# Pool-engine token gathers and result scatters of the expert loop: deeper lookahead, later waits for scatters, wider block tables

A Trainium2 kernel in raw Bass, reviewed for correctness before it was run.

## The reference

~~~python
import jax, jax.numpy as jnp
from jax import lax
import numpy as np
D_MODEL = 1024
BATCH = 1
SEQ = 1024
DEPTH = 1
N_META = 16
HEAD_DIM = 64
ATTN_HEADS = 8
ATTN_WIDTH = ATTN_HEADS * HEAD_DIM
CONV_WIDTH = D_MODEL - ATTN_WIDTH
CONV_GROUPS = CONV_WIDTH // HEAD_DIM
CONV_K = 3
BLOCK_Q = 128
N_EXPERT_GROUPS = 4
EXPERTS_PER_GROUP = 8
N_EXPERTS = N_EXPERT_GROUPS * EXPERTS_PER_GROUP
TOP_K = 2
D_EXPERT = 512
EXPERT_BLOCK = 128
EPS = 1e-6
MASK_VALUE = -1e30
SPLIT_SIZES = (ATTN_WIDTH, ATTN_WIDTH, ATTN_WIDTH, ATTN_HEADS, CONV_WIDTH, CONV_WIDTH, CONV_WIDTH)
PROJ_COLS = sum(SPLIT_SIZES)
SPLIT_POINTS = tuple(int(p) for p in np.cumsum(SPLIT_SIZES)[:-1])
kernel_name = "hymba_fox_shortconv_hiermoe_block"
def rms_norm(x, g):
    xf = x.astype(jnp.float32)
    y = xf * lax.rsqrt(jnp.mean(xf * xf, axis=-1, keepdims=True) + EPS)
    return (y * g.astype(jnp.float32)).astype(x.dtype)
def forgetting_attention(q, k, v, log_f):
    Bsz, T, H, Dh = q.shape
    pad = (-T) % BLOCK_Q
    pw = ((0, 0), (pad, 0), (0, 0), (0, 0))
    q = jnp.pad(q, pw)
    k = jnp.pad(k, pw)
    v = jnp.pad(v, pw)
    log_f = jnp.pad(log_f, ((0, 0), (pad, 0), (0, 0)))
    Tp = T + pad
    nb = Tp // BLOCK_Q
    cum = jnp.cumsum(log_f, axis=1)
    cum_k = cum.transpose(0, 2, 1)
    k_pos = jnp.arange(Tp)
    k_valid = k_pos >= pad
    qb = q.reshape(Bsz, nb, BLOCK_Q, H, Dh).transpose(1, 0, 3, 2, 4)
    cq = cum.reshape(Bsz, nb, BLOCK_Q, H).transpose(1, 0, 3, 2)
    scale = Dh ** -0.5
    def block(args):
        i, qi, ci = args
        s = jnp.einsum('bhqd,bkhd->bhqk', qi, k).astype(jnp.float32) * scale
        s = s + ci[..., None] - cum_k[:, :, None, :]
        q_pos = i * BLOCK_Q + jnp.arange(BLOCK_Q)
        allowed = (k_pos[None, :] <= q_pos[:, None]) & k_valid[None, :]
        s = jnp.where(allowed, s, MASK_VALUE)
        p = jax.nn.softmax(s, axis=-1)
        return jnp.einsum('bhqk,bkhd->bqhd', p.astype(v.dtype), v)
    out = lax.map(block, (jnp.arange(nb), qb, cq))
    out = out.transpose(1, 0, 2, 3, 4).reshape(Bsz, Tp, H, Dh)
    return out[:, pad:]
def short_conv_mixer(b_gate, c_gate, hc, conv_w):
    u = c_gate * hc
    ch = u.shape[-1]
    y = lax.conv_general_dilated(
        u, conv_w[:, None, :].astype(u.dtype), window_strides=(1,),
        padding=[(CONV_K - 1, 0)], dimension_numbers=('NWC', 'WIO', 'NWC'),
        feature_group_count=ch)
    return b_gate * y
def hierarchical_moe(u, w_rg, b_rg, w_re, b_re, w_gate, w_up, w_down):
    Bsz, T, D = u.shape
    N = Bsz * T
    xt = u.reshape(N, D)
    g_prob = jax.nn.softmax((xt @ w_rg).astype(jnp.float32) + b_rg.astype(jnp.float32), axis=-1)
    g_p, g_idx = lax.top_k(g_prob, 1)
    e_logits = ((xt @ w_re).astype(jnp.float32) + b_re.astype(jnp.float32)).reshape(
        N, N_EXPERT_GROUPS, EXPERTS_PER_GROUP)
    e_logits = jnp.take_along_axis(e_logits, g_idx[:, :, None], axis=1)[:, 0]
    e_prob = jax.nn.softmax(e_logits, axis=-1)
    e_p, e_idx = lax.top_k(e_prob, TOP_K)
    gates = g_p * e_p / jnp.sum(e_p, axis=-1, keepdims=True)
    expert_ids = g_idx * EXPERTS_PER_GROUP + e_idx
    A = N * TOP_K
    flat_e = expert_ids.reshape(A)
    flat_tok = jnp.repeat(jnp.arange(N, dtype=jnp.int32), TOP_K)
    flat_w = gates.reshape(A)
    order = jnp.argsort(flat_e)
    se, stok, sw = flat_e[order], flat_tok[order], flat_w[order]
    counts = jnp.bincount(flat_e, length=N_EXPERTS)
    padded = (counts + EXPERT_BLOCK - 1) // EXPERT_BLOCK * EXPERT_BLOCK
    pad_end = jnp.cumsum(padded)
    pad_start = pad_end - padded
    start = jnp.cumsum(counts) - counts
    dest = pad_start[se] + jnp.arange(A) - start[se]
    n_blocks = -(-A // EXPERT_BLOCK) + N_EXPERTS
    R = n_blocks * EXPERT_BLOCK
    buf_tok = jnp.zeros((R,), jnp.int32).at[dest].set(stok)
    buf_w = jnp.zeros((R,), jnp.float32).at[dest].set(sw)
    block_e = jnp.minimum(
        jnp.searchsorted(pad_end, jnp.arange(n_blocks) * EXPERT_BLOCK, side='right'),
        N_EXPERTS - 1)
    xs = xt[buf_tok].reshape(n_blocks, EXPERT_BLOCK, D)
    def expert_block(args):
        xb, e = args
        hdn = jax.nn.silu(xb @ w_gate[e]) * (xb @ w_up[e])
        return hdn @ w_down[e]
    ys = lax.map(expert_block, (xs, block_e)).reshape(R, D)
    out = jax.ops.segment_sum(ys * buf_w[:, None].astype(ys.dtype), buf_tok, num_segments=N)
    return out.reshape(Bsz, T, D)
def hybrid_layer(h, g_mix, w_in, b_forget, q_norm_g, k_norm_g, conv_w, attn_out_g,
                 conv_out_g, w_out, g_ffn, w_rg, b_rg, w_re, b_re, w_gate, w_up, w_down):
    Bsz, T, _ = h.shape
    u = rms_norm(h, g_mix)
    proj = u @ w_in
    q, k, v, f_logit, b_gate, c_gate, hc = jnp.split(proj, SPLIT_POINTS, axis=-1)
    q = rms_norm(q.reshape(Bsz, T, ATTN_HEADS, HEAD_DIM), q_norm_g)
    k = rms_norm(k.reshape(Bsz, T, ATTN_HEADS, HEAD_DIM), k_norm_g)
    v = v.reshape(Bsz, T, ATTN_HEADS, HEAD_DIM)
    log_f = jax.nn.log_sigmoid(f_logit.astype(jnp.float32) + b_forget.astype(jnp.float32))
    attn = forgetting_attention(q, k, v, log_f)
    attn = rms_norm(attn, attn_out_g.reshape(ATTN_HEADS, HEAD_DIM)).reshape(Bsz, T, ATTN_WIDTH)
    conv = short_conv_mixer(b_gate, c_gate, hc, conv_w)
    conv = rms_norm(conv.reshape(Bsz, T, CONV_GROUPS, HEAD_DIM),
                    conv_out_g.reshape(CONV_GROUPS, HEAD_DIM)).reshape(Bsz, T, CONV_WIDTH)
    h = h + jnp.concatenate([attn, conv], axis=-1) @ w_out
    h = h + hierarchical_moe(rms_norm(h, g_ffn), w_rg, b_rg, w_re, b_re, w_gate, w_up, w_down)
    return h
def setup_inputs(seed: int = 0) -> dict:
    key = jax.random.key(seed)
    ks = jax.random.split(key, 20)
    def nrm(k, shape, scale):
        return jax.random.normal(k, shape, jnp.float32) * scale
    return {
        "x": nrm(ks[0], (BATCH, SEQ, D_MODEL), 1.0),
        "meta_tokens": nrm(ks[1], (N_META, D_MODEL), 1.0),
        "norm_mix_g": 1.0 + nrm(ks[2], (DEPTH, D_MODEL), 0.02),
        "w_in": nrm(ks[3], (DEPTH, D_MODEL, PROJ_COLS), D_MODEL ** -0.5),
        "b_forget": jax.random.uniform(ks[4], (DEPTH, ATTN_HEADS), jnp.float32, 1.0, 5.0),
        "q_norm_g": 1.0 + nrm(ks[5], (DEPTH, HEAD_DIM), 0.02),
        "k_norm_g": 1.0 + nrm(ks[6], (DEPTH, HEAD_DIM), 0.02),
        "conv_w": nrm(ks[7], (DEPTH, CONV_K, CONV_WIDTH), CONV_K ** -0.5),
        "attn_out_g": 1.0 + nrm(ks[8], (DEPTH, ATTN_WIDTH), 0.02),
        "conv_out_g": 1.0 + nrm(ks[9], (DEPTH, CONV_WIDTH), 0.02),
        "w_out": nrm(ks[10], (DEPTH, D_MODEL, D_MODEL), D_MODEL ** -0.5),
        "norm_ffn_g": 1.0 + nrm(ks[11], (DEPTH, D_MODEL), 0.02),
        "w_router_group": nrm(ks[12], (DEPTH, D_MODEL, N_EXPERT_GROUPS), D_MODEL ** -0.5),
        "b_router_group": nrm(ks[13], (DEPTH, N_EXPERT_GROUPS), 0.01),
        "w_router_expert": nrm(ks[14], (DEPTH, D_MODEL, N_EXPERTS), D_MODEL ** -0.5),
        "b_router_expert": nrm(ks[15], (DEPTH, N_EXPERTS), 0.01),
        "w_gate": nrm(ks[16], (DEPTH, N_EXPERTS, D_MODEL, D_EXPERT), D_MODEL ** -0.5),
        "w_up": nrm(ks[17], (DEPTH, N_EXPERTS, D_MODEL, D_EXPERT), D_MODEL ** -0.5),
        "w_down": nrm(ks[18], (DEPTH, N_EXPERTS, D_EXPERT, D_MODEL), D_EXPERT ** -0.5),
    }
def reference(x, meta_tokens, norm_mix_g, w_in, b_forget, q_norm_g, k_norm_g, conv_w,
              attn_out_g, conv_out_g, w_out, norm_ffn_g, w_router_group, b_router_group,
              w_router_expert, b_router_expert, w_gate, w_up, w_down):
    Bsz = x.shape[0]
    meta = jnp.broadcast_to(meta_tokens[None].astype(x.dtype), (Bsz, N_META, D_MODEL))
    h = jnp.concatenate([meta, x], axis=1)
    for layer in range(DEPTH):
        h = hybrid_layer(
            h, norm_mix_g[layer], w_in[layer], b_forget[layer], q_norm_g[layer],
            k_norm_g[layer], conv_w[layer], attn_out_g[layer], conv_out_g[layer],
            w_out[layer], norm_ffn_g[layer], w_router_group[layer], b_router_group[layer],
            w_router_expert[layer], b_router_expert[layer], w_gate[layer], w_up[layer],
            w_down[layer])
    return h[:, N_META:]
_drawn_inputs = setup_inputs
def setup_inputs(seed=0):
    import zlib
    import numpy as np
    out = dict(_drawn_inputs(seed))
    spreads = {}
    factors = {'q_norm_g': 3.452,
     'k_norm_g': 3.147,
     'attn_out_g': 3.227,
     'conv_out_g': 3.105,
     'norm_ffn_g': 2.898,
     'b_router_group': 6.689,
     'b_router_expert': 5.342}
    for name, (base, spread) in spreads.items():
        noise = np.random.default_rng([zlib.crc32(name.encode()), seed]).standard_normal(out[name].shape)
        drawn = base * np.exp(spread * noise) if base else spread * noise
        out[name] = __import__('jax').numpy.asarray(drawn.astype(out[name].dtype))
    for name, factor in factors.items():
        out[name] = (out[name] * factor).astype(out[name].dtype)
    return out
~~~

## The kernel before

This version passed the check below.

Parts that the change does not touch are left out, as marked.

~~~python
import concourse.bass as bass
from concourse import mybir
from contextlib import ExitStack
F32 = mybir.dt.float32
BF16 = mybir.dt.bfloat16
I32 = mybir.dt.int32
U32 = mybir.dt.uint32
F32R = mybir.dt.float32r
ALU = mybir.AluOpType
ACT = mybir.ActivationFunctionType
AX = mybir.AxisListType
P = 128
D = 1024
KT = D // P
T = 1024
NT = T // P
META = 16
KEYS = T + META
KPAD = KEYS + META
H = 8
HD = 64
AW = H * HD
CW = D - AW
CT = CW // P
AUG = HD + 2
NG = 4
NE = 32
EG = NE // NG
F = 512
FT = F // P
EPS = 1e-6
NEG = -1e30
MAX_OVER = 2 * T // P - 1
COLS = NE + MAX_OVER + 3
NOWHERE = 1 << 20
VC = (AW + H) // 2
COL_V, COL_F = 2 * AW, 3 * AW
COL_B = 3 * AW + H
COL_C, COL_H = COL_B + CW, COL_B + 2 * CW
BASE = 16512
class Plan:
    def __init__(self, nc, at, end):
        self.nc, self.at, self.end = nc, at, end
    def __call__(self, name, shape, dt=F32):
        n = 1
        for s in shape[1:]:
            n *= s
        size = n * (2 if dt == BF16 else 4)
        t = self.nc.alloc_sbuf_tensor_at(name, list(shape), dt, offset=self.at)
        self.at += -(-size // 32) * 32
        assert self.at <= self.end, (name, self.at, self.end)
        return t
EXTRA = {2: "N", 3: "M", 4: "W", 6: "U", 7: "L"}
def ring_jobs():
    jobs = [("T", NT)] + [("T", t) for t in range(NT)]
    for c in range(CT):
        jobs += [("C", c), ("H", c), ("B", c)]
        if c:
            jobs.append(("R", c - 1))
    jobs += [("V", NT), ("V", 0), ("R", CT - 1)] + [("V", t) for t in range(1, NT)]
    jobs.append(("CUM", 0))
    toks = [NT] + list(range(NT))
    jobs += [("K", NT), ("K", 0)]
    for n in range(1, len(toks)):
        jobs.append(("KT", toks[n - 1]))
        jobs.append(("K", toks[n + 1]) if n + 1 < len(toks) else ("Q", 0))
    jobs += [("KT", NT - 1), ("Q", 1)]
    for t in range(NT):
        jobs.append(("QT", t))
        if t + 2 < NT:
            jobs.append(("Q", t + 2))
    for i in range(NT):
        for h in range(H):
            jobs.append(("S", i, h))
            if i and h in EXTRA:
                jobs.append((EXTRA[h], i - 1))
    jobs += [(k, NT - 1) for k in ("N", "M", "W", "U", "L")]
    jobs += [("LT", 0), ("RANK", 0), ("TABLE", 0)]
    return jobs
JOBS = ring_jobs()
TURN = {job: n for n, job in enumerate(JOBS)}
def side(job):
    return TURN[job] % 2
def uses(job):
    return TURN[job] // 2 + 1
def groups(i):
    blocks = list(range(i + 2))
    n = -(-len(blocks) // 4)
    if n == 1 and len(blocks) > 2:
        n = 2
    cuts = [len(blocks) * g // n for g in range(n + 1)]
    return [blocks[a:b] for a, b in zip(cuts, cuts[1:])]
GROUPS = {}
for _i in range(NT):
    for _h in range(H):
        for _g in range(len(groups(_i))):
            GROUPS[(_i, _h, _g)] = len(GROUPS)
def build(nc, x, meta, g_mix, w_in, b_forget, gq, gk, conv_w, g_attn, g_conv, w_out, g_ffn,
          w_rg, b_rg, w_re, b_re, w_gate, w_up, w_down, out):
    ctx = ExitStack()
    with ctx:
        def sem(name):
            return ctx.enter_context(nc.semaphore(name))
        top = BASE + 212800
        small = Plan(nc, BASE, BASE + 20000)
        ident = small("ident", [P, P])
        identb = small("identb", [P, P], BF16)
        maskb = small("maskb", [P, P + META], BF16)
        tri = small("tri", [P, P])
        tris = small("tris", [P, P])
        ones = small("ones", [P, P])
        blockones = small("blockones", [P, P])
        iota128 = small("iota128", [P, P])
        sel = small("sel", [H, CT, P])
        l2 = small("l2", [P, H])
        l2T = small("l2T", [H, P])
        wr = small("wr", [P, KT, NG + NE])
        gmixT = small("gmixT", [P, KT])
        gattnT = small("gattnT", [P, CT])
        gconvT = small("gconvT", [P, CT])
        convwT = small("convwT", [P, 3, CT])
        bf_b = small("bf_b", [P, H])
        gqk_b = small("gqk_b", [P, 2, HD])
        br_c = small("br_c", [NG + NE, 1])
        stat = small("stat", [P, 2, H])
        ms = small("ms", [P, 4])
        negmax = small("negmax", [P, 2])
        rowsum = small("rowsum", [P, 2, H])
        lT = small("lT", [P, T])
        logits = small("logits", [P, NT, NG + NE])
        tokcode = small("tokcode", [P, NT])
        gates = small("gates", [P, 2, NT])
        eps_b = small("eps_b", [P, 1])
        one_b = small("one_b", [P, 1])
        gtab = small("gtab", [P, COLS], I32)
        stab = small("stab", [P, COLS], I32)
        bexp = small("bexp", [P, COLS], I32)
        last_pair = small("last_pair", [P, 1], I32)
        idxg = small("idxg", [P, 2], I32)
        idxs = small("idxs", [P, 2], I32)
        A0 = small.at
        p = Plan(nc, A0, top)
        uT = p("uT", [P, KT, KEYS])
        ring_at = p.at
        win = p("win", [P, 3, KT, AW + H])
        conv = p("conv", [P, CT, T])
        v_at = p.at
        v = p("v", [P, NT + 1, AW])
        qT_at = p.at
        qT = p("qT", [P, H, T])
        kT = p("kT", [P, H, KPAD])
        kn_at = p.at
        c_ = Plan(nc, qT_at, kn_at)
        xin = c_("xin", [P, 2, D])
        hn = c_("hn", [P, 2, D])
        sqj = c_("sqj", [P, D])
        csb = c_("csb", [P, T + 2])
        uc = c_("uc", [P, T + 2])
        ysq = c_("ysq", [P, T])
        rsb = c_("rsb", [P, T])
        m_ = Plan(nc, kn_at, top)
        kn = m_("kn", [P, 2, H, AUG])
        qn = m_("qn", [P, 2, H, AUG])
        fz = m_("fz", [P, NT + 1, H])
        fe = m_("fe", [P, NT + 1, H])
        lf = m_("lf", [P, NT + 1, H])
        facc = m_("facc", [P, NT + 1, H])
        cum = m_("cum", [P, NT + 1, H])
        sq = m_("sq", [P, AW])
        xr = Plan(nc, kn_at, top)("xr", [P, D])
        a_ = Plan(nc, A0, ring_at)
        probs = a_("probs", [P, 2, KPAD])
        pT = a_("pT", [P, 2, (NT + 1) * P])
        ot = a_("ot", [P, AW])
        rsa = a_("rsa", [P, AW])
        asq = a_("asq", [P, AW])
        aT = a_("aT", [P, CT, P])
        u2T = a_("u2T", [P, KT, P])
        r_ = Plan(nc, ring_at, v_at - 4 * CT * T)
        wo = r_("wo", [P, KT, D])
        h1b = r_("h1b", [P, D])
        u2 = r_("u2", [P, D])
        gffn_b = r_("gffn_b", [P, D])
        u2sq = r_("u2sq", [P, D])
        q_ = Plan(nc, A0, ring_at)
        one0 = q_("one0", [P, NT, NE])
        one1 = q_("one1", [P, NT, NE])
        both = q_("both", [P, NT, NE])
        prev = q_("prev", [P, NT + 1, NE])
        ranks = q_("ranks", [P, NT, NE])
        el = q_("el", [P, NT, NE])
        et = q_("et", [P, NT, NE])
        cmp7 = q_("cmp7", [P, NE, 8])
        t256 = q_("t256", [P, 16, 16])
        oc = Plan(nc, ring_at, v_at)
        rowhot = oc("rowhot", [P, 2 * NT, P])
        colhot = oc("colhot", [P, 2 * NT, COLS])
        over = oc("over", [P, 2, NE])
        nover = oc("nover", [P, NE])
        cnt = oc("cnt", [P, NE])
        bcmp = oc("bcmp", [P, MAX_OVER + 3, NE])
        r8 = [oc(f"r8_{n}", [P, 2, NT]) for n in range(10)]
        r4 = [oc(f"r4_{n}", [P, NT, NG]) for n in range(2)]
        tabf = [oc(f"tabf_{n}", [P, COLS]) for n in range(3)]
        iotag = oc("iotag", [P, NG])
        w_ = Plan(nc, v_at, top)
        wg = w_("wg", [P, 2, KT, F])
        wu = w_("wu", [P, 2, KT, F])
        wd = w_("wd", [P, 2, FT, D])
        raw = {"g": wg, "u": wu, "d": wd}
        f_ = Plan(nc, A0, v_at - 4 * (2 * 2 * D))
        sil = f_("sil", [P, F])
        hid = f_("hid", [P, F])
        xh = f_("xh", [P, KT, P], F32R)
        xl = f_("xl", [P, KT, P], F32R)
        hh = f_("hh", [P, FT, P], F32R)
        hl = f_("hl", [P, FT, P], F32R)
        wh = f_("wh", [P, 2, KT, F], F32R)
        wl = f_("wl", [P, 2, KT, F], F32R)
        e_ = Plan(nc, v_at - 4 * (2 * 2 * D), v_at)
        xg = e_("xg", [P, 2, D])
        yb = e_("yb", [P, 2, D])
        l_ = Plan(nc, v_at, top)
        h1t = l_("h1t", [P, NT, D])
        y0 = l_("y0", [P, NT, D])
        y1 = l_("y1", [P, NT, D])
        ps = ctx.enter_context(nc.psum_tensor("ps", [P, 8, 512], F32))
        OB = 7
        NH = H * NT
        ONE_BANK = NH - H - 1
        def pt_bank(n, no):
            return 6 if no % 2 == 0 or n >= ONE_BANK else 2
        big = ps[:, :, :].rearrange("p b n -> p (b n)")
        def buf(job, width, rows=P):
            at = 3 * 512 * side(job)
            return big[0:rows, at:at + width]
        dram_u2 = nc.dram_tensor("u2_rows", [T, D], F32).ap()
        dram_h1 = nc.dram_tensor("h1_rows", [T, D], F32).ap()
        ys = nc.dram_tensor("expert_rows", [2 * T, D], F32).ap()
        made = [sem("ring_made_0"), sem("ring_made_1")]
        used = [sem("ring_used_0"), sem("ring_used_1")]
        consts = sem("consts")
        gmix_in = sem("gmix_in")
        params = sem("params")
        x_in = [sem("x_in_0"), sem("x_in_1")]
        win_in = [sem(f"win_in_{s}") for s in range(3)]
        rs_ready = sem("rs_ready")
        hn_ready = sem("hn_ready")
        act_step = sem("act_step")
        dve_step = sem("dve_step")
        pool_step = sem("pool_step")
        ysq_ready = sem("ysq_ready")
        rsb_ready = sem("rsb_ready")
        conv_done = sem("conv_done")
        f_ready = sem("f_ready")
        fe_ready = sem("fe_ready")
        lf_ready = sem("lf_ready")
        sq_ready = sem("sq_ready")
        ss_ready = sem("ss_ready")
        rk_ready = sem("rk_ready")
        kn_ready = sem("kn_ready")
        max_ready = sem("max_ready")
        pt_made = sem("pt_made")
        pt_out = [sem("pt_out_even"), sem("pt_out_odd")]
        pv_done = sem("pv_done")
        o_taken = sem("o_taken")
        asq_ready = sem("asq_ready")
        l2_ready = sem("l2_ready")
        rsa_ready = sem("rsa_ready")
        aT_ready = sem("aT_ready")
        wo_ready = sem("wo_ready")
        wo_in = sem("wo_in")
        xr_in = sem("xr_in")
        u2rs_ready = sem("u2rs_ready")
        u2_ready = sem("u2_ready")
        rows_out = sem("u2_rows_out")
        h1_out = sem("h1_rows_out")
        gexp_ready = sem("gexp_ready")
        route_ready = sem("route_ready")
        gate_ask = sem("gate_ask")
        gate_exp = sem("gate_exp")
        wg_in = [sem("wg_in_0"), sem("wg_in_1")]
        wu_in = [sem("wu_in_0"), sem("wu_in_1")]
        wd_in = [sem("wd_in_0"), sem("wd_in_1")]
        xg_in = [sem("xg_in_0"), sem("xg_in_1")]
        x_turned = sem("x_turned")
        xh_ready = sem("xh_ready")
        xl_ready = sem("xl_ready")
        w_high = {m: sem(f"high_parts_{m}") for m in "gud"}
        w_low = {m: sem(f"low_parts_{m}") for m in "gud"}
        w_used = sem("halves_used")
        sil_ready = sem("sil_ready")
        hid_ready = sem("hid_ready")
        hid_turned = sem("hid_turned")
        hh_ready = sem("hh_ready")
        hl_ready = sem("hl_ready")
        y_taken = sem("y_taken")
        ys_out = [sem("ys_out_0"), sem("ys_out_1")]
        idx_ready = sem("idx_ready")
        pool_pass = sem("pool_pass")
        yb_free = sem("yb_free")
        all_out = sem("all_expert_rows_out")
        y_in = [sem(f"y_in_{t}") for t in range(NT)]
        fin_ready = sem("fin_ready")
        fin_out = sem("fin_out")
        def wait_made(eng, job):
            eng.wait_ge(made[side(job)], uses(job))
        def wait_used(eng, job):
            eng.wait_ge(used[side(job)], uses(job))
        toks = [NT] + list(range(NT))
        def rows(t):
            return META if t == NT else P
        def u_cols(t):
            return (0, META) if t == NT else (META + P * t, META + P * (t + 1))
        w_in_sems = {"g": wg_in, "u": wu_in, "d": wd_in}
        def used_after(m, b):
# ... lines 317 to 327 left out
        NPAR = 12
# ... lines 329 to 339 left out
        def _(sp):
# ... lines 341 to 349 left out
                if u >= 3:
                    wait_made(sp, ("B", u - 3))
                if u < CT:
                    for n, col in enumerate((COL_B, COL_C, COL_H)):
                        sp.dma_start(win[:, s, :, P * n:P * (n + 1)],
                                     w_in_k[:, :, col + P * u:col + P * (u + 1)]).then_inc(win_in[s], 16)
                else:
                    col = (COL_V, AW, 0)[u - CT]
                    n = AW + H if col == COL_V else AW
                    sp.dma_start(win[:, s, :, 0:n], w_in_k[:, :, col:col + n]).then_inc(win_in[s], 16)
            load_x(0)
            load_x(1)
            sp.dma_start(gmixT[:, :], g_mix.rearrange("(k p) -> p k", p=P),
                         allow_slow_non_contiguous=True).then_inc(gmix_in, 16)
            load_x(2)
            load_chunk(0)
            for n in range(3, NT + 1):
                load_x(n)
            load_chunk(1)
            load_chunk(2)
            for u in range(3, CT + 3):
                load_chunk(u)
            wait_made(sp, ("Q", NT - 1))
            sp.dma_start(wo[:, :, :], w_out.rearrange("(k p) c -> p k c", p=P)).then_inc(wo_in, 16)
            sp.dma_start(gffn_b[:, :], g_ffn.partition_broadcast(P)).then_inc(wo_in, 16)
            for i in range(NT):
                if i:
                    wait_used(sp, ("W", i - 1))
                sp.dma_start(xr[:, :], x[P * i:P * (i + 1), :]).then_inc(xr_in, 16)
            sp.wait_ge(pv_done, NH)
            def load_expert(e, s):
                sp.dma_start(wg[:, s, :, :], w_gate[e].rearrange("(k p) f -> p k f", p=P)).then_inc(wg_in[s], 16)
                sp.dma_start(wu[:, s, :, :], w_up[e].rearrange("(k p) f -> p k f", p=P)).then_inc(wu_in[s], 16)
                sp.dma_start(wd[:, s, :, :], w_down[e].rearrange("(k p) f -> p k f", p=P)).then_inc(wd_in[s], 16)
            load_expert(0, 0)
            wait_used(sp, ("W", NT - 1))
            load_expert(1, 1)
            sp.wait_ge(route_ready, 1)
            last = sp.value_load(last_pair[0:1, 0:1], min_val=NE - 2, max_val=NE + MAX_OVER - 1)
            with sp.Fori(2, last + 2, 2) as i:
                for s in range(2):
                    e = sp.value_load(bexp[0:1, bass.ds(i + s, 1)], min_val=0, max_val=NE - 1)
                    for m, src in (("g", w_gate), ("u", w_up), ("d", w_down)):
                        sp.wait_ge(w_low[m], 2 * (i + s) - 2)
                        sp.dma_start(raw[m][:, s, :, :], src[bass.ds(e, 1)].rearrange("o (k p) f -> p (o k) f", p=P)
                                     ).then_inc(w_in_sems[m][s], 16)
            sp.wait_ge(all_out, 1)
            for t in range(NT):
                for dst, src in ((h1t, dram_h1[P * t:P * (t + 1), :]), (y0, ys[P * t:P * (t + 1), :]),
                                 (y1, ys[T + P * t:T + P * (t + 1), :])):
                    sp.dma_start(dst[:, t, :], src).then_inc(y_in[t], 16)
        @block.gpsimd
        def _(pool):
            count = [0]
            def then(ins):
                count[0] += 1
                ins.then_inc(pool_step, 1)
                pool.wait_ge(pool_step, count[0])
            for tile_, value in ((ident, 0.0), (identb, 0.0), (maskb, 0.0), (tri, 1.0), (tris, 1.0),
                                 (ones, 1.0), (sel, 0.0), (eps_b, EPS), (one_b, 1.0), (blockones, 0.0), (lf, 0.0), (fz, 0.0), (kn, 1.0), (qn, 1.0)):
                then(nc.gpsimd.memset(tile_[:], value))
            for tile_, op, fill in ((ident, ALU.not_equal, 1.0), (identb, ALU.not_equal, 1.0)):
                then(nc.gpsimd.affine_select(out=tile_[:], in_=tile_[:], compare_op=op, fill=fill, base=0,
                                             pattern=[[-1, P]], channel_multiplier=1))
            then(nc.gpsimd.affine_select(out=maskb[:], in_=maskb[:], compare_op=ALU.is_ge, fill=NEG, base=0,
                                         pattern=[[-1, P + META]], channel_multiplier=1))
            then(nc.gpsimd.affine_select(out=sel[:].rearrange("h c (r d) -> h c r d", r=2),
                                         in_=sel[:].rearrange("h c (r d) -> h c r d", r=2),
                                         compare_op=ALU.not_equal, fill=EPS, base=0,
                                         pattern=[[-2, CT], [-1, 2], [0, HD]], channel_multiplier=1))
            then(nc.gpsimd.affine_select(out=tri[:], in_=tri[:], compare_op=ALU.is_ge, fill=0.0, base=0,
                                         pattern=[[1, P]], channel_multiplier=-1))
            then(nc.gpsimd.affine_select(out=tris[:], in_=tris[:], compare_op=ALU.is_gt, fill=0.0, base=0,
                                         pattern=[[1, P]], channel_multiplier=-1))
            for n in range(2):
                then(nc.gpsimd.memset(blockones[HD * n:HD * (n + 1), HD * n:HD * (n + 1)], 1.0 / HD))
            then(nc.gpsimd.iota(iota128[:], pattern=[[1, P]], base=0, channel_multiplier=0,
                                allow_small_or_imprecise_dtypes=True))
            nc.gpsimd.iota(tokcode[:], pattern=[[P, NT]], base=1, channel_multiplier=1,
                           allow_small_or_imprecise_dtypes=True).then_inc(consts, 1)
            slow = dict(allow_slow_non_contiguous=True)
            pool.dma_start(wr[:, :, 0:NG], w_rg.rearrange("(k p) c -> p k c", p=P), **slow).then_inc(params, 16)
            pool.dma_start(wr[:, :, NG:], w_re.rearrange("(k p) c -> p k c", p=P), **slow).then_inc(params, 16)
            pool.dma_start(gattnT[:, :], g_attn.rearrange("(k p) -> p k", p=P), **slow).then_inc(params, 16)
            pool.dma_start(gconvT[:, :], g_conv.rearrange("(k p) -> p k", p=P), **slow).then_inc(params, 16)
            for n in range(3):
                pool.dma_start(convwT[:, n, :], conv_w[n].rearrange("(k p) -> p k", p=P),
                               **slow).then_inc(params, 16)
            pool.dma_start(bf_b[:, :], b_forget.partition_broadcast(P)).then_inc(params, 16)
            pool.dma_start(gqk_b[:, 0, :], gq.partition_broadcast(P)).then_inc(params, 16)
            pool.dma_start(gqk_b[:, 1, :], gk.partition_broadcast(P)).then_inc(params, 16)
            pool.dma_start(br_c[0:NG, :], b_rg.unsqueeze(1), **slow).then_inc(params, 16)
            pool.dma_start(br_c[NG:, :], b_re.unsqueeze(1), **slow).then_inc(params, 16)
            pool.wait_ge(conv_done, CT)
            nc.gpsimd.memset(kT[:, :, KEYS:], 0.0).then_inc(consts, 1)
            for i in range(NT):
                wait_used(pool, ("W", i))
                pool.dma_start(dram_h1[P * i:P * (i + 1), :], h1b[:, :]).then_inc(h1_out, 16)
                pool.wait_ge(u2_ready, i + 1)
                pool.dma_start(dram_u2[P * i:P * (i + 1), :], u2[:, :]).then_inc(rows_out, 16)
            nc.gpsimd.memset(xg[:], 0.0).then_inc(pool_step, 1)
            count[0] += 1
            pool.wait_ge(pool_step, count[0])
            pool.wait_ge(rows_out, 16 * NT)
            pool.wait_ge(route_ready, 1)
            last_token, last_row = pool.to_reg(T - 1), pool.to_reg(2 * T - 1)
            for s in range(2):
                nc.gpsimd.tensor_copy(idxg[:, s:s + 1], gtab[:, s:s + 1]).then_inc(idx_ready, 1)
                pool.wait_ge(idx_ready, s + 1)
                nc.gpsimd.indirect_dma_start(
                    out=xg[:, s, :], out_offset=None, in_=dram_u2[:, :],
                    in_offset=bass.IndirectOffsetOnAxis(ap=idxg[:, s:s + 1].bitcast(U32), axis=0),
                    bounds_check=last_token, oob_is_err=False).then_inc(xg_in[s], 16)
                pool.sem_inc(yb_free, 1)
            last = pool.value_load(last_pair[0:1, 0:1], min_val=NE - 2, max_val=NE + MAX_OVER - 1)
            def gather(b, s):
                pool.wait_ge(x_turned, b - 1)
                nc.gpsimd.tensor_copy(idxg[:, s:s + 1], gtab[:, bass.ds(b, 1)]).then_inc(idx_ready, 1)
                pool.wait_ge(idx_ready, 2 * b - 1)
                pool.sem_inc(pool_pass, 1)
                nc.gpsimd.indirect_dma_start(
                    out=xg[:, s, :], out_offset=None, in_=dram_u2[:, :],
                    in_offset=bass.IndirectOffsetOnAxis(ap=idxg[:, s:s + 1].bitcast(U32), axis=0),
                    bounds_check=last_token, oob_is_err=False).then_inc(xg_in[s], 16)
            def scatter(b, s, n_idx):
                nc.gpsimd.tensor_copy(idxs[:, s:s + 1], stab[:, bass.ds(b, 1)]).then_inc(idx_ready, 1)
                pool.wait_ge(idx_ready, n_idx)
                pool.wait_ge(y_taken, b + 2)
                pool.sem_inc(pool_pass, 1)
                nc.gpsimd.indirect_dma_start(
                    out=ys[:, :], in_=yb[:, s, :], in_offset=None,
                    out_offset=bass.IndirectOffsetOnAxis(ap=idxs[:, s:s + 1].bitcast(U32), axis=0),
                    bounds_check=last_row, oob_is_err=False).then_inc(ys_out[s], 16)
                pool.wait_ge(ys_out[s], 16 * ((b - s) // 2 + 1))
                pool.sem_inc(yb_free, 1)
            with pool.Fori(0, last, 2) as i:
                for s in range(2):
                    gather(i + s + 2, s)
                    scatter(i + s, s, 2 * (i + s) + 4)
            for s in range(2):
                scatter(last + s, s, 2 * last + 3 + s)
            pool.wait_ge(h1_out, 16 * NT)
            pool.sem_inc(all_out, 1)
        @block.tensor
        def _(pe):
            mm = nc.tensor.matmul
            def start(job):
                if uses(job) > 1:
                    pe.wait_ge(used[side(job)], uses(job) - 1)
            def done(job, last):
                last.then_inc(made[side(job)], 1)
            def turn_x(t, n):
                job = ("T", t)
                start(job)
                pe.wait_ge(hn_ready, n + 1)
                r = rows(t)
                for k in range(KT):
                    last = nc.tensor.transpose(buf(job, KT * P)[:, P * k:P * k + r],
                                               hn[0:r, n % 2, P * k:P * (k + 1)], ident[0:r, 0:r])
                done(job, last)
            def wait_chunk(u):
                per = [3 if n < CT else 1 for n in range(CT + 3)]
                pe.wait_ge(win_in[u % 3], 16 * sum(per[n] for n in range(u + 1) if n % 3 == u % 3))
            def channels(kind, c):
                job = (kind, c)
                start(job)
                sect = {"B": 0, "C": 1, "H": 2}[kind]
                n_chunk, size, at = (2, 512, META) if kind == "B" else (3, (T + 2) // 3, META - 2)
                for j in range(n_chunk):
                    for k in range(KT):
                        last = mm(ps[:, 3 * side(job) + j, 0:size], win[:, c % 3, k, P * sect:P * (sect + 1)],
                                  uT[:, k, at + size * j:at + size * (j + 1)], start=(k == 0), stop=(k == KT - 1))
                done(job, last)
            def conv_mean(c):
                job = ("R", c)
                start(job)
                pe.wait_ge(ysq_ready, c + 1)
                for j in range(2):
                    last = mm(ps[:, 3 * side(job) + j, :], blockones[:, :], ysq[:, 512 * j:512 * (j + 1)],
                              start=True, stop=True)
                done(job, last)
            def tokens(job, slot, n_chunk, size):
                t = job[1]
                a, b = u_cols(t)
                start(job)
                for j in range(n_chunk):
                    for k in range(KT):
                        last = mm(ps[0:rows(t), 3 * side(job) + j, 0:size], uT[:, k, a:b],
                                  win[:, slot, k, size * j:size * (j + 1)], start=(k == 0), stop=(k == KT - 1))
                done(job, last)
            def turn_heads(job, n):
                kind, t = job
                start(job)
                pe.wait_ge(kn_ready, n + 1)
                src, at = (kn, toks.index(t)) if kind == "KT" else (qn, t)
                r = rows(t)
                for h in range(H):
                    last = nc.tensor.transpose(buf(job, H * P)[0:AUG, P * h:P * h + r], src[0:r, at % 2, h, :],
                                               ident[0:r, 0:r])
                done(job, last)
            def scores(n):
                i, h = heads[n]
                job = ("S", i, h)
                start(job)
                q = qT[0:AUG, h, P * i:P * (i + 1)]
                b0 = 3 * side(job)
                size = width(i) // banks(i)
                for b in range(banks(i)):
                    diag = b == banks(i) - 1
                    mm(ps[:, b0 + b, 0:size], q, kT[0:AUG, h, size * b:size * (b + 1)], start=True, stop=not diag)
                at = META + P * i - size * b
                done(job, mm(ps[:, b0 + b, at:size], identb[:, :], maskb[:, 0:size - at], start=False, stop=True))
            def turn(n, g):
                no = group_no(n, g)
                if g == 0:
                    wait_used(pe, ("S", *heads[n]))
                if no >= 2:
                    pe.wait_ge(pt_out[no % 2], no // 2)
                if n >= ONE_BANK:
                    pe.wait_ge(pt_out[(no - 1) % 2], (no - 1) // 2 + 1)
                for m, j in enumerate(groups(heads[n][0])[g]):
                    at = max(0, META + P * (j - 1))
                    last = nc.tensor.transpose(ps[:, pt_bank(n, no), P * m:P * (m + 1)],
                                               probs[:, n % 2, at:at + P], ident[:, :])
                last.then_inc(pt_made, 1)
            def times_v(n, part, parts):
                i, h = heads[n]
                gs = groups(i)
                if part == 0 and h == 0 and i:
                    pe.wait_ge(o_taken, i)
                blocks = [(g, j) for g, js in enumerate(gs) for j in js]
                for g, j in blocks[len(blocks) * part // parts:len(blocks) * (part + 1) // parts]:
                    no = group_no(n, g)
                    if j == gs[g][0]:
                        pe.wait_ge(pt_out[no % 2], no // 2 + 1)
                    r, t = (META, NT) if j == 0 else (P, j - 1)
                    a = HD * (h % 2)
                    last = mm(ps[a:a + HD, OB, P * (h // 2):P * (h // 2 + 1)], v[0:r, t, HD * h:HD * (h + 1)],
                              pT[0:r, n % 2, P * j:P * (j + 1)], start=(j == 0), stop=(j == i + 1))
                    if j == i + 1:
                        last.then_inc(pv_done, 1)
            def extra(kind, i):
                job = (kind, i)
                start(job)
                b0 = 3 * side(job)
                if kind == "N":
                    pe.wait_ge(l2_ready, i + 1)
                    last = nc.tensor.transpose(ps[0:H, b0, 0:P], l2[:, :], ident[:, :])
                elif kind == "M":
                    pe.wait_ge(asq_ready, i + 1)
                    wait_used(pe, ("N", i))
                    mm(ps[:, b0, :], blockones[:, :], asq[:, :], start=True, stop=False)
                    for c in range(CT):
                        last = mm(ps[:, b0, P * c:P * (c + 1)], sel[:, c, :], l2T[:, :], start=False,
                                  stop=(c == CT - 1))
                elif kind == "W":
# ... lines 606 to 701 left out
            for m in range(2 * NT):
                last = mm(ps[:, 3 * side(job), 0:COLS], rowhot[:, m, :], colhot[:, m, :],
                          start=(m == 0), stop=(m == 2 * NT - 1))
            done(job, last)
            pe.wait_ge(route_ready, 1)
            final = pe.value_load(last_pair[0:1, 0:1], min_val=NE - 2, max_val=NE + MAX_OVER - 1)
            def turn_tokens(b, s):
                pe.wait_ge(xg_in[s], 16 * ((b - s) // 2 + 1))
                for k in range(KT):
                    last = nc.tensor.transpose(big[:, P * k:P * (k + 1)], xg[:, s, P * k:P * (k + 1)], ident[:, :])
# ... lines 712 to 751 left out
            turn_tokens(1, 1)
            with pe.Fori(0, final, 2) as i:
                for s in range(2):
                    blocks(i + s, s, True)
# ... lines 756 to 759 left out
        def _(act):
            count = [0]
            A = nc.scalar.activation
# ... lines 763 to 886 left out
            nc.scalar.sem_inc(y_taken, 1)
            last = act.value_load(last_pair[0:1, 0:1], min_val=NE - 2, max_val=NE + MAX_OVER - 1)
            def high_x(b):
                act.wait_ge(x_turned, b + 1)
# ... lines 891 to 921 left out
            high_x(1)
            with act.Fori(0, last, 2) as i:
                for s in range(2):
                    blocks(i + s, s, True)
# ... lines 926 to 934 left out
        def _(dve):
            count = [0]
            V = nc.vector
# ... lines 938 to 1171 left out
            NX = COLS - NE
            then(V.tensor_tensor(bcmp[:, 0:NX, :], end.unsqueeze(1).broadcast_to([P, NX, NE]),
                                 bc(iota128[:, 0:NX], [P, NX, NE]), ALU.is_le))
            then(V.tensor_reduce(tabf[0][:, 0:NX], bcmp[:, 0:NX, :], AX.X, ALU.add))
            V.tensor_scalar(bexp[:, NE:], tabf[0][:, 0:NX], float(NE - 1), None, ALU.min)
            V.tensor_copy(bexp[:, 0:NE], iota128[:, 0:NE])
# ... lines 1178 to 1197 left out
            for k in range(2):
                for t in range(NT):
                    m = NT * k + t
                    V.tensor_scalar(rowhot[:, m, :], iota128[:, :], row[:, k, t:t + 1], None, ALU.is_equal)
                    ins = V.tensor_scalar(colhot[:, m, :], iota128[:, 0:COLS], col[:, k, t:t + 1],
                                          code[:, k, t:t + 1], ALU.is_equal, ALU.mult)
            ins.then_inc(gate_ask, 1)
            job = ("TABLE", 0)
            wait_made(dve, job)
            c, pad, hi = (tabf[n][:, :] for n in range(3))
            V.tensor_copy(c, buf(job, COLS)).then_inc(used[side(job)], 1)
            wait_used(dve, job)
            then(V.tensor_scalar(pad, c, 0.5, float(NOWHERE), ALU.is_lt, ALU.mult))
# ... lines 1211 to 1214 left out
            dve.wait_ge(route_ready, 1)
            last = dve.value_load(last_pair[0:1, 0:1], min_val=NE - 2, max_val=NE + MAX_OVER - 1)
            def rest(dst, src, high_part):
                return V.tensor_tensor(dst, src, high_part.bitcast(F32), ALU.subtract)
# ... lines 1219 to 1247 left out
            low_x(1)
            with dve.Fori(0, last, 2) as i:
                for s in range(2):
                    blocks(i + s, s, True)
# ... lines 1252 to 1260 left out
_ORDER = ["x", "meta_tokens", "norm_mix_g", "w_in", "b_forget", "q_norm_g", "k_norm_g", "conv_w", "attn_out_g",
          "conv_out_g", "w_out", "norm_ffn_g", "w_router_group", "b_router_group", "w_router_expert",
          "b_router_expert", "w_gate", "w_up", "w_down"]
def kernel(**inputs):
    import numpy as _np
    import concourse.bacc as _bacc
    from concourse import mybir as _mybir
    from concourse.bass_utils import run_bass_kernel_spmd as _run
    nc = _bacc.Bacc("TRN2", target_bir_lowering=False, num_devices=1)
    arrays, args = {}, []
    for name in _ORDER:
# ... lines 1272 to 1275 left out
        args.append(nc.dram_tensor(f"in_{name}", a.shape, _mybir.dt.from_np(a.dtype), kind="ExternalInput").ap())
    args.append(nc.dram_tensor("out_0", (T, D), F32, kind="ExternalOutput").ap())
# ... lines 1278 to 1281 left out
~~~

## The change

The Pool engine used to wait for each expert block's scatter before it moved on. The new order gathers four blocks ahead of the scatter, and it checks that a scatter has landed only after the next block's scatter is queued, so scatter latency is hidden. The first two blocks move to a prologue and the loop runs from block 2 to block `last + 1`. The block tables gain three columns so that the lookahead past the last real block reads padding, which the bounds check drops.

~~~diff
--- before.py
+++ after.py
@@ -30,9 +30,9 @@
 FT = F // P
 EPS = 1e-6
 NEG = -1e30
 MAX_OVER = 2 * T // P - 1
-COLS = NE + MAX_OVER + 3
+COLS = NE + MAX_OVER + 6
 NOWHERE = 1 << 20
 VC = (AW + H) // 2
 COL_V, COL_F = 2 * AW, 3 * AW
 COL_B = 3 * AW + H
@@ -197,9 +197,9 @@
         colhot = oc("colhot", [P, 2 * NT, COLS])
         over = oc("over", [P, 2, NE])
         nover = oc("nover", [P, NE])
         cnt = oc("cnt", [P, NE])
-        bcmp = oc("bcmp", [P, MAX_OVER + 3, NE])
+        bcmp = oc("bcmp", [P, COLS - NE, NE])
         r8 = [oc(f"r8_{n}", [P, 2, NT]) for n in range(10)]
         r4 = [oc(f"r4_{n}", [P, NT, NG]) for n in range(2)]
         tabf = [oc(f"tabf_{n}", [P, COLS]) for n in range(3)]
         iotag = oc("iotag", [P, NG])
@@ -461,12 +461,12 @@
                     in_offset=bass.IndirectOffsetOnAxis(ap=idxg[:, s:s + 1].bitcast(U32), axis=0),
                     bounds_check=last_token, oob_is_err=False).then_inc(xg_in[s], 16)
                 pool.sem_inc(yb_free, 1)
             last = pool.value_load(last_pair[0:1, 0:1], min_val=NE - 2, max_val=NE + MAX_OVER - 1)
-            def gather(b, s):
+            def gather(b, s, n_idx):
                 pool.wait_ge(x_turned, b - 1)
                 nc.gpsimd.tensor_copy(idxg[:, s:s + 1], gtab[:, bass.ds(b, 1)]).then_inc(idx_ready, 1)
-                pool.wait_ge(idx_ready, 2 * b - 1)
+                pool.wait_ge(idx_ready, n_idx)
                 pool.sem_inc(pool_pass, 1)
                 nc.gpsimd.indirect_dma_start(
                     out=xg[:, s, :], out_offset=None, in_=dram_u2[:, :],
                     in_offset=bass.IndirectOffsetOnAxis(ap=idxg[:, s:s + 1].bitcast(U32), axis=0),
@@ -479,16 +479,26 @@
                 nc.gpsimd.indirect_dma_start(
                     out=ys[:, :], in_=yb[:, s, :], in_offset=None,
                     out_offset=bass.IndirectOffsetOnAxis(ap=idxs[:, s:s + 1].bitcast(U32), axis=0),
                     bounds_check=last_row, oob_is_err=False).then_inc(ys_out[s], 16)
-                pool.wait_ge(ys_out[s], 16 * ((b - s) // 2 + 1))
+            def free_result(s, n):
+                pool.wait_ge(ys_out[s], 16 * n)
                 pool.sem_inc(yb_free, 1)
-            with pool.Fori(0, last, 2) as i:
+            gather(2, 0, 3)
+            gather(3, 1, 4)
+            gather(4, 0, 5)
+            scatter(0, 0, 6)
+            gather(5, 1, 7)
+            scatter(1, 1, 8)
+            free_result(0, 1)
+            with pool.Fori(2, last + 2, 2) as i:
                 for s in range(2):
-                    gather(i + s + 2, s)
-                    scatter(i + s, s, 2 * (i + s) + 4)
+                    gather(i + s + 4, s, 2 * (i + s) + 5)
+                    scatter(i + s, s, 2 * (i + s) + 6)
+                    free_result(1 - s, i // 2 + s)
             for s in range(2):
-                scatter(last + s, s, 2 * last + 3 + s)
+                pool.wait_ge(ys_out[s], 16 * (last // 2 + 1))
+                pool.wait_ge(xg_in[s], 16 * (last // 2 + 3))
             pool.wait_ge(h1_out, 16 * NT)
             pool.sem_inc(all_out, 1)
         @block.tensor
         def _(pe):
~~~

## The check

The check is the build for the chip, then a run in the instruction-level simulator with its race detector on. The run must end, and the outputs must be finite and agree with the reference within bounds. The ways it can end:

A. it passes
B. a data race: two accesses to the same memory (SBUF, PSUM or DRAM) that nothing orders, a PSUM bank conflict among them
C. a semaphore race: a wait that different increments can meet, or an increment or clear that is not ordered with a wait and can change what the wait sees
D. deadlock or hang: instructions wait on each other for ever, whether the build finds the cycle, the simulator stops, or the run times out
E. NaN or inf turns up in an output or on the way
F. wrong values: finite, but they differ from the reference by more than the check allows
G. a read of memory that was never written or still holds another tile's data, or an access out of bounds
H. the build refuses the kernel: no space, an operand or instruction that the hardware rules do not allow, or a check of the builder such as low-precision accumulation
I. the chip stops the program with an error

## The review, before the run

**Gathers against `x_turned` (highest risk).** `gather(b, s, n_idx)` begins with `pool.wait_ge(x_turned, b - 1)`, which asks that block b-2 has left `xg[:, s]`. The semaphore rises by one per block turned on the tensor engine, since `high_x(b)` waits for `b + 1`.

The tensor engine is unchanged: it turns blocks 0 and 1, then runs `pe.Fori(0, final, 2)` with `blocks(i + s, s, True)`. Part of that code is not shown, but the old version bounds it. `turn_tokens` waits for `xg_in[s]` at `16 * ((b - s) // 2 + 1)`, and the old Pool code gathered only blocks 0 to `last + 1`. A program that passed can therefore have turned at most `last + 2` blocks, so `x_turned` ends at `last + 2`.

The new Pool loop is `pool.Fori(2, last + 2, 2)` with `gather(i + s + 4, s, ...)`. The final trip has i = last:
- s = 0 is block `last + 4`, which waits for `x_turned >= last + 3`.
- s = 1 is block `last + 5`, which waits for `last + 4`.

With last = 30, the smallest value allowed, the counter stops at 32 and Pool waits for 33. With last = 46 it stops at 48 and Pool waits for 49.

Blocks `last + 2` and `last + 3` can be gathered, because the last two real blocks were turned. They are never turned themselves, so their slots are never released. Pool stops before `scatter(last, 0)`. `all_out` is then never raised, and the sync engine stays at `sp.wait_ge(all_out, 1)`. Routing does not affect this.

The epilogue's `16 * (last // 2 + 3)` on `xg_in[s]` shows that the overshoot is intended. Nothing supplies the two missing `x_turned` increments.

**Lookahead before the last trip.** `gather(i + 4)` needs block i+2 turned, which happens within `blocks(i)`. The result slot for block i was released by the preceding `free_result(0, ...)`. No cycle there.

**`idx_ready`.** The first two copies make 2; the prologue gives 3, 4, 5, 6, 7, 8. Trip i = 2 expects 9, 10, 11, 12, matching `2 * (i + s) + 5` and `+ 6`. Safe.

**`ys_out`, `yb_free`, `idxs`.** `free_result(0, 1)` follows scatter 1. Trip 2 calls `free_result(1, 1)` and `free_result(0, 2)`. Each slot's previous scatter is confirmed before `idxs[:, s]` is overwritten, and slots are freed in block order. Safe.

**`idxg` and `xg` reuse.** `x_turned >= b - 1` implies that gather b-2 landed and was read. Safe.

**Scatters in flight together.** Scatters b and b+1 now overlap on `ys`. Their valid rows are disjoint, since each (token, choice) pair has one row, and padding is dropped by `bounds_check`. A race detector that took the whole of `ys` as the destination could object. That is the main alternative outcome.

**Table width.** `COLS` goes from 50 to 53. The highest gather column is 46 + 5 = 51, or 52 if the loop bound is taken loosely. `gtab`, `stab` and `bexp` go from 200 to 212 bytes, and both round to 224, so the small plan does not move.

**The `oc` plan.** It grows from 15808 to 16384 bytes and its tail now reaches 512 bytes into `wl`, which begins at `ring_at + 15872`. The overlapped tail is part of `tabf` and `iotag`. The low parts there appear to be written by the vector engine, after its own `route_ready` wait. `bcmp` has 21 rows, matching `NX`. Safe.

**Numerics.** No arithmetic on values changes.

The place that deserves least trust is the last trip of the Pool loop, at the wait inside `gather`.

Chances: A 5%, B 6%, C 2%, D 83%, E 0%, F 1%, G 1%, H 1%, I 1%.

Forecast: D.

## The result

The version deadlocked.

~~~text
DeadlockException: Deadlock detected!
simulate(): machine quiescent with 18 timeline(s) still parked — deadlock:
  core 0 I-306: parked on SemWait { wait: SyncWait { sync_type: semaphore, id: 177, ant_name: Some("all_expert_rows_out"), wait_mode: sem_ge_imm, wait_value: Some(1), wait_reg: None }, receive_overhead_ns: 0 }
  core 0 I-4636: parked on SemWait { wait: SyncWait { sync_type: semaphore, id: 176, ant_name: Some("yb_free"), wait_mode: sem_ge_reg, wait_value: None, wait_reg: Some("Activation_tmp_4619") }, receive_overhead_ns: 8 }
  core 0 I-4638: parked on DeviceAcquire { device: Engine { engine: Activation, component: WAIT_STAGE }, role: OTHER, parts: DeviceParts { mask: 65535, mode: 0 } }
  core 0 I-5827: parked on SemWait { wait: SyncWait { sync_type: semaphore, id: 178, ant_name: Some("y_in_0"), wait_mode: sem_ge_imm, wait_value: Some(48), wait_reg: None }, receive_overhead_ns: 7 }
  core 0 I-5829: parked on DeviceAcquire { device: Engine { engine: DVE, component: WAIT_STAGE }, role: OTHER, parts: DeviceParts { mask: 65535, mode: 0 } }
  core 0 I-5831: parked on DeviceAcquire { device: Engine { engine: DVE, component: WAIT_STAGE }, role: OTHER, parts: DeviceParts { mask: 65535, mode: 0 } }
  core 0 I-5833: parked on DeviceAcquire { device: Engine { engine: DVE, component: WAIT_STAGE }, role: OTHER, parts: DeviceParts { mask: 65535, mode: 0 } }
  core 0 I-5835: parked on DeviceAcquire { device: Engine { engine: DVE, component: WAIT_STAGE }, role: OTHER, parts: DeviceParts { mask: 65535, mode: 0 } }
  core 0 I-5837: parked on DeviceAcquire { device: Engine { engine: DVE, component: WAIT_STAGE }, role: OTHER, parts: DeviceParts { mask: 65535, mode: 0 } }
  core 0 I-5839: parked on DeviceAcquire { device: Engine { engine: DVE, component: WAIT_STAGE }, role: OTHER, parts: DeviceParts { mask: 65535, mode: 0 } }
  core 0 I-5841: parked on DeviceAcquire { device: Engine { engine: DVE, component: WAIT_STAGE }, role: OTHER, parts: DeviceParts { mask: 65535, mode: 0 } }
  core 0 I-5843: parked on DeviceAcquire { device: Engine { engine: DVE, component: WAIT_STAGE }, role: OTHER, parts: DeviceParts { mask: 65535, mode: 0 } }
  core 0 I-5851: parked on DeviceAcquire { device: Engine { engine: DVE, component: ISSUE_QUEUE }, role: OTHER, parts: DeviceParts { mask: 65535, mode: 0 } }
  core 0 I-5866: parked on SemWait { wait: SyncWait { sync_type: semaphore, id: 97, ant_name: Some("barrier_Pool_Activation_PE_DVE_SP_release"), wait_mode: sem_ge_imm, wait_value: Some(1), wait_reg: None }, rec
~~~

## The repair

A later version passed the same check. Against the failing version:

~~~diff
--- before.py
+++ after.py
@@ -484,26 +484,30 @@
                 pool.wait_ge(ys_out[s], 16 * n)
                 pool.sem_inc(yb_free, 1)
             gather(2, 0, 3)
             gather(3, 1, 4)
             gather(4, 0, 5)
             scatter(0, 0, 6)
             gather(5, 1, 7)
             scatter(1, 1, 8)
             free_result(0, 1)
-            with pool.Fori(2, last + 2, 2) as i:
+            with pool.Fori(2, last, 2) as i:
                 for s in range(2):
                     gather(i + s + 4, s, 2 * (i + s) + 5)
                     scatter(i + s, s, 2 * (i + s) + 6)
                     free_result(1 - s, i // 2 + s)
             for s in range(2):
+                scatter(last + s, s, 2 * last + 5 + s)
+                if s == 0:
+                    free_result(1, last // 2)
+            for s in range(2):
                 pool.wait_ge(ys_out[s], 16 * (last // 2 + 1))
-                pool.wait_ge(xg_in[s], 16 * (last // 2 + 3))
+                pool.wait_ge(xg_in[s], 16 * (last // 2 + 2))
             pool.wait_ge(h1_out, 16 * NT)
             pool.sem_inc(all_out, 1)
         @block.tensor
         def _(pe):
             mm = nc.tensor.matmul
             def start(job):
                 if uses(job) > 1:
                     pe.wait_ge(used[side(job)], uses(job) - 1)
             def done(job, last):
~~~

## Which parts matter

Each of these was run through the same check:

- only the part of the repair at lines 493 to 493 (from `with pool.Fori(2, last + 2, 2) as i:`) of the failing version: deadlocked, as before
- only the part of the repair at lines 499 to 500 (from `pool.wait_ge(ys_out[s], 16 * (last // 2 + 1))`) of the failing version: deadlocked, as before

## Why

The Pool loop runs one trip too far for its own gathers. The fault is `with pool.Fori(2, last + 2, 2) as i:` together with a body that calls `gather(i + s + 4, s, ...)`.

**Supply.** The old Pool code gathered blocks 0 to `last + 1` and the program passed, so the tensor engine can have turned no more than `last + 2` blocks. The change leaves that engine alone. `x_turned` therefore ends at `last + 2`.

**Demand.** A gather of block b begins with `pool.wait_ge(x_turned, b - 1)`. In the trip i = last, s = 0 gathers block `last + 4` and waits for `last + 3`. With last = 30 that is 33 against 32. No instruction anywhere makes the missing increment, so this is a wait without a signaller rather than a cycle.

**How the message follows.** In Pool's code, `gather(last + 4, 0)` stands before `scatter(last, 0)`, before `free_result(1, last // 2)` and before `pool.sem_inc(all_out, 1)`. All three are held back.
- Activation: `yb_free` stands at 2 + 1 + (last - 2) = `last + 1`. Its next increment is that `free_result`. If block b asks for b + 1, Activation stops at block `last + 1`, which fits its parked line on `yb_free`. Its own wait is among the lines left out.
- Sync: `sp.wait_ge(all_out, 1)` stands before the final loads, and it is the line parked on `all_expert_rows_out`.
- Vector: `y_in_0` at 48 needs three of those loads at 16 each. The vector engine is past its expert loop, which argues against a stall in the middle of the loop.

**The repair.** It has two parts, and each run alone still deadlocked.
- `with pool.Fori(2, last, 2) as i:` removes the impossible gathers. The highest block gathered is now `last + 3`, which waits for `last + 2`, exactly the supply. Alone, it also drops scatters `last` and `last + 1`. `ys_out[0]` then reaches 16 × (last / 2), while the epilogue waits for `16 * (last // 2 + 1)`.
- The epilogue part restores the two scatters without gathers. `2 * last + 5 + s` continues `idx_ready`, which the shortened loop leaves at 2 × last + 4. `free_result(1, last // 2)` between them hands Activation its last result slot. `16 * (last // 2 + 2)` counts the gathers really made per slot. Alone, the loop still reaches the gather of block `last + 4`.

Together they cure the fault: every Pool wait counted above now has a matching increment, and the version passes. The wider `COLS`, `bcmp` and the prologue are untouched by the repair and play no part.

**Not settled.** The tool text is cut off before all 18 timelines appear, and no printed line is identifiable as Pool's. Pool's position comes from the arithmetic. The runs of parts do not separate the new `xg_in` count from the added scatters. By count, keeping `+ 3` would hang too (not run).

## On a chip

The same hang would be expected on a chip, because the missing `x_turned` increments are absent from the program itself and do not depend on timing. The Trainium skill's page "Debugging Trainium Hangs" lists unsatisfiable semaphore waits among the causes of kernel hangs, which end in an execution timeout. No chip run is shown.

## The review in hindsight

The forecast was right in letter. The arithmetic and the repair support its place, though no printed line shows where Pool stopped. The deciding step was to bound `x_turned` without seeing the tensor engine's tail: the old Pool code gathered only blocks 0 to `last + 1`, so "A program that passed can therefore have turned at most `last + 2` blocks". Setting the last trip's `b - 1` against that bound gave the two missing increments.

It also foresaw that sync would stay at `sp.wait_ge(all_out, 1)`, which the tool text shows.

One gap is small. The review checked `yb_free` slot by slot but did not carry the count to the point where Pool stops. There it stands at `last + 1`, with the next increment behind the stuck gather. If block b asks for b + 1, that would have predicted Activation parked on `yb_free` as well.

The main alternative it left open was the overlapping scatters on `ys`; the larger `oc` plan it judged safe. The repaired version keeps both and passes, so neither was a fault under this check.

## What to carry to other kernels

When a change deepens the lookahead of one engine's loop, set the largest wait value of its last trip against the total number of increments the other engine makes over the whole run. If the wait exceeds that total, one cure is to end the loop earlier and finish the remaining work in an epilogue that does not look ahead. Moving the loop bound alone is not enough: work dropped from the loop must reappear after it, and every later total (here `ys_out`, `xg_in`, `idx_ready`) must be counted again. Padding a table so that the lookahead indices are in range does not supply the semaphore increments those extra steps wait for.
